# A change to a kernel

A Trainium2 kernel in Tile. Each change is traced through the code before it is run; then its result is given, and at the end why.

## The inputs

From the reference program:

~~~python
D_MODEL = 1024
BATCH = 1
SEQ = 1024
DEPTH = 2
EPS = 1e-6
ROPE_THETA = 10000.0
MASK_VALUE = -1e30
DN_HEADS = 4
DN_DK = 128
DN_DV = 128
DN_CONV = 4
DN_CHUNK = 64
SC_CHANNELS = 512
SC_CONV = 3
HG_HEADS = 4
HG_DK = 128
HG_DV = 128
HG_CHUNK = 64
SWA_PATTERNS = ((128, 1), (512, 4), (2048, 16))
SWA_HEADS = 4
SWA_DH = 128
FFN_HIDDEN = -(-8 * D_MODEL // (3 * 256)) * 256
DN_W = DN_HEADS * DN_DK
DN_VW = DN_HEADS * DN_DV
AB_SPLITS = (2 * DN_W + DN_VW, DN_VW, DN_HEADS, DN_HEADS, SC_CHANNELS, SC_CHANNELS, SC_CHANNELS)
AB_IN = sum(AB_SPLITS)
AB_OUT = DN_VW + SC_CHANNELS
HG_W = HG_HEADS * HG_DK
HG_VW = HG_HEADS * HG_DV
SWA_W = len(SWA_PATTERNS) * SWA_HEADS * SWA_DH
CD_SPLITS = (HG_W, HG_W, HG_VW, HG_VW, SWA_W, SWA_W, SWA_W)
CD_IN = sum(CD_SPLITS)
CD_OUT = HG_VW + SWA_HEADS * SWA_DH
N_EVEN = (DEPTH + 1) // 2
N_ODD = DEPTH // 2
kernel_name = 'hybrid_deltanet_shortconv_hgrn2_dilated_swa'
_drawn_inputs = setup_inputs
def setup_inputs(seed: int = 0) -> dict:
    key = jax.random.key(seed)
    keys = iter(jax.random.split(key, 24))
    f32 = jnp.float32
    def dense(shape, fan_in):
        return jax.random.normal(next(keys), shape, f32) * (fan_in ** -0.5)
    def gain(shape):
        return 1.0 + 0.02 * jax.random.normal(next(keys), shape, f32)
    x = jax.random.normal(next(keys), (BATCH, SEQ, D_MODEL), f32)
    norm_mix_g = gain((DEPTH, D_MODEL))
    norm_ffn_g = gain((DEPTH, D_MODEL))
    norm_final_g = gain((D_MODEL,))
    ab_w_in = dense((N_EVEN, D_MODEL, AB_IN), D_MODEL)
    dn_conv_w = dense((N_EVEN, DN_CONV, 2 * DN_W + DN_VW), DN_CONV)
    dn_a_log = jnp.log(jax.random.uniform(next(keys), (N_EVEN, DN_HEADS), f32, 1.0, 16.0))
    dt = jnp.exp(jax.random.uniform(next(keys), (N_EVEN, DN_HEADS), f32, math.log(1e-3), math.log(1e-1)))
    dn_dt_bias = dt + jnp.log(-jnp.expm1(-dt))
    dn_norm_g = gain((N_EVEN, DN_DV))
    sc_conv_w = dense((N_EVEN, SC_CONV, SC_CHANNELS), SC_CONV)
    ab_w_out = dense((N_EVEN, AB_OUT, D_MODEL), AB_OUT)
    cd_w_in = dense((N_ODD, D_MODEL, CD_IN), D_MODEL)
    hg_lower_bounds = 0.1 * jax.random.normal(next(keys), (N_ODD, HG_W), f32)
    hg_norm_g = gain((N_ODD, HG_DV))
    cd_w_out = dense((N_ODD, CD_OUT, D_MODEL), CD_OUT)
    ffn_w_gate = dense((DEPTH, D_MODEL, FFN_HIDDEN), D_MODEL)
    ffn_w_up = dense((DEPTH, D_MODEL, FFN_HIDDEN), D_MODEL)
    ffn_w_down = dense((DEPTH, FFN_HIDDEN, D_MODEL), FFN_HIDDEN)
    return {'x': x, 'norm_mix_g': norm_mix_g, 'norm_ffn_g': norm_ffn_g, 'norm_final_g': norm_final_g,
            'ab_w_in': ab_w_in, 'dn_conv_w': dn_conv_w, 'dn_a_log': dn_a_log, 'dn_dt_bias': dn_dt_bias,
            'dn_norm_g': dn_norm_g, 'sc_conv_w': sc_conv_w, 'ab_w_out': ab_w_out,
            'cd_w_in': cd_w_in, 'hg_lower_bounds': hg_lower_bounds, 'hg_norm_g': hg_norm_g,
            'cd_w_out': cd_w_out, 'ffn_w_gate': ffn_w_gate, 'ffn_w_up': ffn_w_up, 'ffn_w_down': ffn_w_down}
def setup_inputs(seed=0):
    import zlib
    import numpy as np
    out = dict(_drawn_inputs(seed))
    spreads = {}
    factors = {'norm_ffn_g': 3.262, 'norm_final_g': 2.998, 'dn_norm_g': 7.178, 'hg_norm_g': 8.0}
    for name, (base, spread) in spreads.items():
        noise = np.random.default_rng([zlib.crc32(name.encode()), seed]).standard_normal(out[name].shape)
        drawn = base * np.exp(spread * noise) if base else spread * noise
        out[name] = jnp.asarray(drawn.astype(out[name].dtype))
    for name, factor in factors.items():
        out[name] = (out[name] * factor).astype(out[name].dtype)
    return out
~~~

## The kernel

This version passes the check below. Parts that the changes do not touch are left out, as marked.

~~~python
from contextlib import ExitStack
import numpy as np
import concourse.bass as bass
import concourse.tile as tile
from concourse import mybir
from concourse._compat import with_exitstack
F32 = mybir.dt.float32
F32R = mybir.dt.float32r
I32 = mybir.dt.int32
AF = mybir.ActivationFunctionType
ALU = mybir.AluOpType
PSUM = bass.MemoryType.PSUM
DRAM = bass.MemoryType.DRAM
MULT, ADD, SUB, MAX, MIN = ALU.mult, ALU.add, ALU.subtract, ALU.max, ALU.min
P = 128
T_LEN = 1024
DM = 1024
KT = DM // P
NH = 2
HT = 512
ALL = slice(0, HT)
EPS = 1e-6
# ... lines 23 to 28 stand in the diff
LV_SMALL = (1, 2, 4, 8, 16)
CX = 3 * P + P + 96
def weight_chunks():
    n = [("ab", j) for j in range(16)] + [("abg", j) for j in range(12)] + [("abo", j) for j in range(8)]
    n += [("cd", j) for j in range(52)] + [("cdo", j) for j in range(8)]
    for layer in range(2):
        n += [("g", layer, f) for f in range(NF)] + [("u", layer, f) for f in range(NF)]
# ... lines 36 to 42 stand in the diff
    def pool(name, side="left", space=None):
        kw = {} if space is None else {"space": space}
        if space is None:
            kw["side"] = side
        if space is not DRAM:
            kw["reuse_waits"] = "tile"
        return tc.tile_pool(name=name, bufs=1, **kw)
    hnp = ctx.enter_context(pool("hnp"))
    ring = ctx.enter_context(pool("ring", side="right"))
    const = ctx.enter_context(pool("const", side="right"))
    ps = ctx.enter_context(pool("ps", space=PSUM))
    dr = ctx.enter_context(pool("dr", space=DRAM))
# ... lines 55 to 63 left out
    V.memset(onesn, 1.0 / DM)
# ... lines 65 to 67 left out
    def psg():
        return ps.tile([P, HT], F32, tag="g", name="psg", bufs=2)
    def psu():
        return ps.tile([P, HT], F32, tag="u", name="psu", bufs=3)
    def psm():
        return ps.tile([P, HT], F32, tag="m", name="psm", bufs=3)
    def split(hi, lo, src, eng=V):
        S.copy(hi, src)
        eng.tensor_tensor(lo, src, hi.bitcast(F32), op=SUB)
    def unit():
        return ring.tile([P, 2, DM], F32R, tag="w", name="w", bufs=4)
    def wload(*names):
        us = []
        for n in names:
            us.append(unit())
            raw = ring.tile([P, DM], F32, tag="raw", name="raw", bufs=2)
            dma(raw, w_all[W_AT[n]])
            split(us[-1][:, 0, :], us[-1][:, 1, :], raw)
        return us
    def wk(w, i):
        return tuple(w[i][:, z, :].rearrange("p (k c) -> p k c", k=KT) for z in range(2))
    def mm3(o, terms, first=True, last=True, **kw):
        n = len(terms)
        for i, (lh, ll, rh, rl) in enumerate(terms):
            T.matmul(o, lh, rh, start=first and i == 0, stop=False, **kw)
            T.matmul(o, lh, rl, start=False, stop=False, **kw)
            T.matmul(o, ll, rh, start=False, stop=last and i == n - 1, **kw)
    def hk(hn, z, k):
        return hn[k // KH][z][:, k % KH, :]
    def proj(w, hn, order=range(KT), o=None, first=True, last=True):
        o = psu() if o is None else o
        mm3(o, [(w[0][:, k, :], w[1][:, k, :], hk(hn, 0, k), hk(hn, 1, k)) for k in order], first, last)
        return o
    def quarter(pool_=None, name="hn"):
        p, n = (hnp, 8) if pool_ is None else (pool_, 6)
        return tuple(p.tile([P, KH, HT], F32R, tag="hn", name=name + "hl"[z], bufs=n) for z in range(2))
    hd = [[dr.tile([P, KT, HT], F32, name=f"hd{j}{i}") for i in range(NH)] for j in range(3)]
    cat = [[dr.tile([KT, P, HT], F32, name=f"cat{i}{j}") for j in range(NH)] for i in range(2)]
    class Trunk:
        def __init__(self, es):
            self.hp = es.enter_context(pool("trunk", side="right"))
            self.short = es.enter_context(ExitStack())
            self.p = self.short.enter_context(pool("tmp", side="right"))
            self.h = {}
            self.acc, self.sq = {}, {}
        def tmp(self, tag, shape=(HT,), bufs=1, dt=F32):
            return self.p.tile([P] + list(shape), dt, tag=tag, name=tag, bufs=bufs)
        def begin(self, half, src, ds=range(KT)):
            self.h[half] = [self.hp.tile([P, KH, HT], F32, tag=f"h{half}{i}", name=f"h{half}{i}", bufs=1)
                            for i in range(2)]
            self.load(half, src, ds)
        def load(self, half, src, ds):
            for d in ds:
# ... lines 121 to 137 stand in the diff
        def rms(self, half, cols=ALL, between=lambda: None):
            a = self.acc[half][:, cols]
            q = self.sq.pop(half)
            if cols.stop == HT:
                del self.acc[half]
            n = (cols.stop - cols.start) // P
            st = psm()
            for i, x in enumerate((a, q)):
                for j in range(n):
                    T.matmul(st[:, j:j + 1], x[:, j * P:(j + 1) * P], onesn, start=i + j == 0, stop=i == 1,
                             skip_group_check=True)
            v = self.tmp("v4", (4,), 2)[:, 0:n]
            V.tensor_scalar(v, st[:, 0:n], EPS, None, op0=ADD)
            r = self.tmp("r4", (4,), 2)[:, 0:n]
            G.tensor_tensor(r, v, mhalf[:, 0:n], op=ALU.pow)
            between()
            return r
        def spread(self, r):
            n = r.shape[1]
            pb = psm()[:, 0:n * P]
            for j in range(n):
                T.matmul(pb[:, j * P:(j + 1) * P], r[:, j:j + 1].to_broadcast([P, P]), ident, start=True, stop=True)
            return pb
        def save(self, half, d, dst):
            dma(dst[:, d, :], self.at(half, d))
        def scale(self, half, row, pb, ks=range(KT)):
            for k in ks:
                h = self.at(half, k)
                V.scalar_tensor_tensor(h, h, vec[:, row + k:row + k + 1], pb, op0=MULT, op1=MULT)
        def norm(self, half, row, dg=None):
            pb = self.spread(self.rms(half) if dg is None else dg)
            hn = [quarter(), quarter()]
            for k in range(KT):
                self.scale(half, row, pb, (k,))
                split(hk(hn, 0, k), hk(hn, 1, k), self.at(half, k))
            return hn
    def splits(q, src, ks=((0, 2), (2, 4)), eng=V):
        for a, b in ks:
            split(q[0][:, a:b, :], q[1][:, a:b, :], src[:, a:b, :], eng)
    def norm_first(tr, row, dg):
        pb = tr.spread(dg)
        b11, b21 = quarter(), quarter()
        for i, q in enumerate((b11, b21)):
            for k in (0, 2):
                tr.scale(0, row, pb, range(i * KH + k, i * KH + k + 2))
                splits(q, tr.h[0][i], ((k, k + 2),))
        return b11, b21
    class Up:
# ... lines 186 to 191 stand in the diff
            self.loads = 0
        def raw(self, kind, f, spare=False):
            t = self.left.tile([P, DM], F32, tag="spare", name="raw", bufs=1) if spare else \
                ring.tile([P, DM], F32, tag="raw", name="raw", bufs=2)
            dma(t, w_all[W_AT[kind, self.layer, f]])
            return t
        def take(self):
            self.n += 1
            i = self.n - 9
            return self.right.tile([P, 2, DM], F32R, tag=f"w{i % 6}", name="w", bufs=1) if i >= 0 and i % 6 < 2 else unit()
        def part(self, f, src, left, right, later=None, u=None):
            u = u or self.take()
            c = slice(0 if left else HT, DM)
            if later:
                S.copy(u[:, 0, c], src[:, c])
                later(lambda: V.tensor_tensor(u[:, 1, c], src[:, c], u[:, 0, c].bitcast(F32), op=SUB))
            else:
                split(u[:, 0, c], u[:, 1, c], src[:, c])
            self.named(f, u, left, right)
        def named(self, f, u, left, right):
            v = u.rearrange("p z (k c) -> p z k c", k=KT)
            for i, n in enumerate((left, right)):
                if n:
                    self.units[f][n] = tuple(v[:, z, i * KH:(i + 1) * KH] for z in range(2))
        def sums(self, a, b):
            s = self.left.tile([P, DM], F32, tag="s", name="ws", bufs=1)
            G.tensor_tensor(s[:, HT:], b[:, :HT], b[:, HT:], op=ADD)
            G.tensor_tensor(s[:, :HT], s[:, HT:], a[:, :HT], op=SUB)
            return s
        def part_a(self, f, a):
            self.part(f, a, "a11", "a12")
        def part_b(self, f, s):
            self.part(f, s, "s2", "s1")
        def part_c(self, f, a, b):
            G.tensor_tensor(b[:, :HT], a[:, :HT], b[:, :HT], op=SUB)
            self.part(f, b, "s3", "a22")
        def part_d(self, f, a, s):
            G.tensor_tensor(a[:, HT:], a[:, HT:], s[:, :HT], op=SUB)
            self.part(f, a, None, "s4")
        def weights(self, f):
            self.loads += 2
            a, b = self.raw("g", f, self.loads % 3 == 2), self.raw("u", f, self.loads % 3 == 0)
            self.part_a(f, a)
            s = self.sums(a, b)
            self.part_b(f, s)
            self.part_c(f, a, b)
            self.part_d(f, a, s)
        def prod(self, o, f, name, b, first=True, last=True):
            w = self.units[f][name]
            mm3(o, [(w[0][:, k, :], w[1][:, k, :], b[0][:, k, :], b[1][:, k, :]) for k in range(KH)], first, last,
                skip_group_check=True)
        def p1(self, f, b):
            self.x[f] = psu()
            self.prod(self.x[f], f, "a11", b)
        def p2(self, f, b, y):
            self.y[f] = y
            self.prod(y, f, "a12", b)
        def snap(self, f):
            g = self.g1[f] = self.gate()
            S.copy(g, self.x[f])
            return g
        def add11(self, f, g):
            V.tensor_tensor(g, g, self.y.pop(f), op=ADD)
# ... lines 255 to 268 stand in the diff
            S.copy(s, self.x[f])
        def p7(self, f, t3):
            self.prod(self.x[f], f, "s3", t3, first=False)
            c = self.c22[f] = self.kept(f >= 3, "c22")
            S.copy(c, self.x[f])
            V.tensor_tensor(c, c, self.z[f], op=ADD)
        def hidden(self):
            return self.right.tile([P, HT], F32, tag="hid", name="hid", bufs=4)
        def end(self, f, t4, b22):
            x, z = self.x.pop(f), self.z.pop(f)
            self.prod(x, f, "a22", t4, first=False)
# ... lines 280 to 285 stand in the diff
            V.tensor_tensor(h, self.u2.pop(f), z, op=ADD)
# ... lines 287 to 292 stand in the diff
            return todo[0]
        def run(self, tr, row, b11, b21, hx, close, left, right):
            E = mybir.EngineType
            with tc.manual_schedule(engines={E.PE, E.DVE, E.Activation, E.Pool}):
                b22, t3, t4 = self.turn(tr, row, b11, b21, hx, close, left, right)
            t1, t2 = self.t12
            self.weights(3)
            self.p7(2, t3)
            for f in range(3, NF):
                if f > 3:
                    self.weights(f)
# ... lines 304 to 316 stand in the diff
            xa = hx.tile([P, 2, DM], F32, tag="hn", name="xa", bufs=6)
            xu = hx.tile([P, 2, DM], F32R, tag="hn", name="xu", bufs=6)
            for i, kind in enumerate("gu"):
                dma(xa[:, i, :], w_all[W_AT[kind, self.layer, 1]])
            ga, sa = xa[:, 0, :], xa[:, 1, :]
            w2 = self.raw("g", 2, True)
            u0, g0 = (ring.tile([P, DM], F32, tag="raw", name="raw", bufs=2) for _ in range(2))
            dma(g0, w_all[W_AT["g", self.layer, 0]])
            dma(u0, w_all[W_AT["u", self.layer, 0]])
            V.tensor_tensor(sa[:, HT:], sa[:, :HT], sa[:, HT:], op=ADD)
            sub(V, sa[:, :HT], sa[:, HT:], ga[:, :HT])
            split(xu[:, 0, :], xu[:, 1, :], sa)
# ... lines 329 to 337 left out
            dg = tr.rms(1, between=low)
            self.p2(0, b21, psg())
            pb = tr.spread(dg)
            self.p1(1, b11)
            self.p2(1, b21, psg())
            self.p1(2, b11)
            self.p2(2, b21, psm())
            tr.short.close()
            self.snaps = left("snaps")
            (a0, b0), (a1, b1) = tr.h[0], tr.h[1]
            lo, hi = slice(0, 2), slice(2, 4)
            t1, b22 = quarter(name="t1"), quarter(name="b22")
            t2, t3, t4 = quarter(hx, "t2"), quarter(hx, "t3"), quarter(hx, "t4")
            self.t12 = t1, t2
            def comb(t, dst, x, y, between=lambda: None):
                for c in (lo, hi):
                    sub(V, dst[:, c, :], x[:, c, :], y[:, c, :])
                    high(t, dst, (c,))
                    if c is lo:
                        between()
            def high(t, src, cs=(lo, hi)):
                for c in cs:
                    S.copy(t[0][:, c, :], src[:, c, :])
            def rest(t, src):
                for c in (lo, hi):
                    sub(V, t[1][:, c, :], src[:, c, :], t[0][:, c, :].bitcast(F32))
# ... lines 364 to 371 left out
            u1 = self.raw("u", 1)
            tr.scale(1, row, pb, range(KH, KT))
            low = self.prepared(0, g0, None, "s4")
            low()
            u2 = self.raw("u", 2)
            sub(G, u1[:, :HT], ga[:, :HT], u1[:, :HT])
            rest(t1, a0)
            self.p5(0, t1, psm())
            self.p5(1, t1, psm())
            g.append(self.snap(1))
            comb(t2, a0, b1, a0)
            rest(t2, a0)
            self.add11(0, g[0])
            g.append(self.snap(2))
            high(b22, b1)
            V.tensor_tensor(sa[:, HT:], u2[:, :HT], u2[:, HT:], op=ADD)
# ... lines 388 to 392 left out
            comb(t3, a1, b1, a1, low)
            self.p6(1, t2)
            rest(t3, a1)
            self.p5(2, t1, psg())
            low = self.prepared(1, u1, "s3", "a22")
            comb(t4, b0, b0, a0, low)
            self.p6(2, t2)
            rest(t4, b0)
            rest(b22, b1)
            close()
            self.right = right("up")
            us = [self.take()]
            self.first = [self.hidden()]
            self.p7(0, t3)
            us.append(self.take())
            self.right.tile([P, 32], F32, name="pad")
            self.p7(1, t3)
            self.add11(1, g[1])
            self.gate11(0)
            self.gate11(1)
            low = self.prepared(1, s, None, "s4", us[0])
            low()
            low = self.prepared(2, u2, "s3", "a22", us[1])
            low()
            self.add11(2, g[2])
            self.part(2, w2, None, "s4")
            self.end(0, t4, b22)
            self.gate11(2)
# ... lines 421 to 489 stand in the diff
            if k // KH not in qs:
                qs[k // KH] = quarter()
            f = hp.tile([P, HT], F32, tag="m", name="cin", bufs=4 - layer)
            dma(f, cat_d[k])
            split(hk(qs, 0, k), hk(qs, 1, k), f)
        tr.begin(half, src)
        for d0 in range(0, KT, 2):
            w = wload((name, d0), (name, d0 + 1))
            for i in range(2):
                o = proj(wk(w, i), qs, order, psg() if i else psu())
                h = tr.at(half, d0 + i)
                V.tensor_tensor(h, h, o, op=ADD)
                tr.piece(half, d0 + i)
                tr.save(half, d0 + i, hd[2 * layer][half])
                yield
    def mixer_ab(hn, rb, hp, tr, first, second, close):
        scr_n = dr.tile([4, 32, 32, 32], F32, name="scr_n")
        scr_y = dr.tile([4, 32, 32, 32], F32, name="scr_y")
        scr_c = dr.tile([8, P, 4, CX], F32, name="scr_c")
        scr_d = dr.tile([4, 8, P], F32, name="scr_d")
        scr_z = dr.tile([NH, P, 4, HT], F32, name="scr_z")
        catd = cat[0]
        front = ExitStack()
        fp = front.enter_context(pool("front"))
        masks = fp.tile([P, 2, P], F32, name="masks")
        dma(masks.rearrange("p a b -> p (a b)"), c_f[:, C_TRI:C_RM])
# ... lines 516 to 518 left out
        wqk, wvz = first
        def lead(o, half, carry=None):
# ... lines 521 to 528 left out
        os3 = [proj(wk(wqk, 0), hn[0]), proj(wk(wqk, 1), hn[0])]
        r = tr.rms(0)
        os3.append(proj(wk(wvz, 0), hn[0], range(KH), last=False))
        pb = tr.spread(r)
        proj(wk(wvz, 0), hn[0], range(KH, KT), os3[2], first=False)
        second(0)
        S.copy(rb[0], pb)
        for which, o in enumerate(os3):
            early[0, which] = lead(o, 0)
        early[0, 3] = proj(wk(wvz, 1), hn[0])
# ... lines 539 to 545 left out
        with ExitStack() as es:
# ... lines 547 to 552 left out
            raw = fp.tile([P, KT, 8], F32, name="wba_raw")
# ... lines 554 to 557 left out
            def scalars():
                with ExitStack() as e2:
# ... lines 560 to 574 left out
                    t1, t2, t3, t4 = (bp.tile([P, 8, 4], F32, name=f"bt{i}") for i in range(4))
# ... lines 576 to 624 left out
            def short_conv(tick):
# ... lines 626 to 630 left out
                for hh in range(2):
                    wb = wload(("abg", 2 * hh), ("abg", 2 * hh + 1))
                    for i in range(2):
# ... lines 634 to 637 left out
                        for half in range(NH):
# ... lines 639 to 646 left out
                            for j in range(3):
                                src = cs[:, half * HT + j:half * HT + j + HT]
# ... lines 649 to 654 left out
                            ob = halves(wk(wb, i), half)
# ... lines 656 to 661 left out
            if True:
                ap_ = ea.enter_context(pool("apool", side="right"))
                def at(tag, shape=(HT,), bufs=2, p=ap_):
                    return p.tile([P] + list(shape), F32, tag=tag, name=tag, bufs=bufs)
                def conv_silu(h, which, w, half, carry, d):
# ... lines 667 to 673 left out
                    for j in range(4):
                        src = xp[:, j:j + HT]
# ... lines 676 to 741 left out
                def step(u, i):
                    k = plan.get(u, "AxBx")[i]
                    if k == "S":
                        next(sc_, None)
                    elif k in waiting and waiting[k]:
                        g = waiting[k].pop(0)
                        next(g, None)
                        if k == "A":
                            waiting["B"].append(g)
                for u in range(8):
# ... lines 752 to 766 left out
                    waiting["A"].append(chunk_mats(h, half, kk, v))
            def inverses():
# ... lines 769 to 783 left out
                with ExitStack() as e2:
# ... lines 785 to 813 left out
                    for i in range(2):
                        yts.append(xp_.tile([P, 4, P], F32, name=f"yt{i}"))
                        G.memset(yts[i], 0.0)
                        x64s.append(xp_.tile([64, 4, 64], F32, name=f"x64{i}"))
# ... lines 818 to 822 left out
            def delta(yd, xd, load_al, load_cx):
# ... lines 824 to 910 left out
                            V.scalar_tensor_tensor(sn[:, h, :], sp_[:, h, :], sca["gt"][:, c, h:h + 1],
                                                   p2[:, h * P:(h + 1) * P], op0=MULT, op1=ADD)
# ... lines 913 to 949 left out
                def levels(*fs):
                    fs = [(f, c) for f, c in fs if 0 <= c < 8]
# ... lines 952 to 989 left out
    def mixer_cd(hn, hp, second, close):
# ... lines 991 to 995 left out
        with ExitStack() as es:
# ... lines 997 to 1015 left out
            raw = vec[:, R_LB:R_LB + 4]
# ... lines 1017 to 1051 left out
            def hgrn(h, half, states):
# ... lines 1053 to 1079 left out
                def blocks(od, a, x):
# ... lines 1081 to 1144 left out
                last = half == NH - 1
# ... lines 1146 to 1188 left out
            def hgrn_gates():
                ws = [wload(("cd", 12 + 2 * i), ("cd", 13 + 2 * i)) for i in range(2)]
# ... lines 1191 to 1205 left out
            def swa_v(p, tick):
                w = wload(*(("cd", 40 + p * 4 + i) for i in range(4)))
                v = [u.rearrange("p z (k e) -> p z k e", k=2) for u in w]
                def part(o, tt, ks):
                    t = slice(tt % 4 * P, tt % 4 * P + P)
                    mm3(o, [(hk(hn[tt // 4], 0, k)[:, t], hk(hn[tt // 4], 1, k)[:, t], v[k // 2][:, 0, k % 2],
                             v[k // 2][:, 1, k % 2]) for k in ks], ks[0] == 0, ks[-1] == KT - 1)
# ... lines 1213 to 1258 left out
            class Attend:
# ... lines 1260 to 1264 left out
                def blocks(self, n):
# ... lines 1266 to 1319 left out
            def combine(h, g, ol, sums):
                t, st = [ol], [sums]
                for p in range(2):
                    a = tl(f"cm{p}", (4, 132))
                    dma(a[:, :, 0:P + 2],
                        scr_o[h, p, g * HT:(g + 1) * HT].rearrange("(j i) d -> i j d", i=P)[:, :, 0:P + 2])
                    t.append(a)
                    st.append(a[:, :, P:P + 2])
                yield
                mx, dn, w3, tmp = tl("mx", (4,)), tl("dn", (4,)), tl("w3", (3, 4)), tl("tmp4", (4,))
                V.tensor_tensor(mx, st[0][:, :, 0], st[1][:, :, 0], op=MIN)
                V.tensor_tensor(mx, mx, st[2][:, :, 0], op=MIN)
                for p in range(3):
                    V.tensor_tensor(w3[:, p, :], st[p][:, :, 0], mx, op=SUB)
                S.activation(w3, w3, AF.Exp, scale=-1.0)
                for p in range(3):
                    d = dn if p == 0 else tmp
                    V.tensor_tensor(d, w3[:, p, :], st[p][:, :, 1], op=MULT)
                    if p:
                        V.tensor_tensor(dn, dn, tmp, op=ADD)
                V.reciprocal(tmp, dn)
                for p in range(3):
                    V.tensor_tensor(w3[:, p, :], w3[:, p, :], tmp, op=MULT)
                    V.tensor_tensor(t[p][:, :, 0:P], t[p][:, :, 0:P],
                                    w3[:, p, :, None].to_broadcast([P, 4, P]), op=MULT)
                    if p:
                        V.tensor_tensor(t[0][:, :, 0:P], t[0][:, :, 0:P], t[p][:, :, 0:P], op=ADD)
                yield
                yield
                o = psu()
                for j in range(4):
                    T.transpose(o[:, j * P:(j + 1) * P], t[0][:, j, 0:P], ident)
                go = tl("sw", bufs=2)
                S.copy(go, o)
                dma(catd[g][4 + h], go)
# ... lines 1355 to 1426 left out
    tr = Trunk(es)
# ... lines 1428 to 1431 left out
    hn = [[quarter(), quarter()] for _ in range(NH)]
# ... lines 1433 to 1437 left out
        V.scalar_tensor_tensor(lo, x, g, hi.bitcast(F32), op0=MULT, op1=SUB)
    def second(step, r=[]):
# ... lines 1440 to 1448 left out
    def coming(name):
        u, raw = unit(), ring.tile([P, DM], F32, tag="raw", name="raw", bufs=2)
# ... lines 1451 to 1467 left out
    first = [[arrived(*w0)], []]
# ... lines 1469 to 1482 left out
    squares(0, range(5, KT))
    residual = x_t
    def finish(half, dg):
        pb = tr.spread(dg)
        for k in range(KT):
            tr.scale(half, R_FIN, pb, (k,))
            if k % 2:
                dma(out[half, k - 1:k + 1].rearrange("k p t -> p k t"), tr.h[half][k // KH][:, k % KH - 1:k % KH + 1, :])
    def gain(half, d, cols=ALL):
        h = tr.at(half, d)[:, cols]
        S.activation(h, h, AF.Copy, scale=vec[:, R_FIN + d:R_FIN + d + 1])
    def scaled(half, cols, pb):
        for a, b in ((0, 4), (4, 6), (6, 8)):
            h = tr.h[half][a // KH][:, a % KH:a % KH + b - a, cols]
            V.tensor_tensor(h, h, pb[:, None, :].to_broadcast([P, b - a, pb.shape[1]]), op=MULT)
            dma(out[half, a:b, :, cols].rearrange("k p t -> p k t"), h)
    for layer in range(2):
        if layer == 0:
            mixer_ab(hn, rb, hp, tr, first, second, es.close)
        else:
            dg1 = tr.rms(1)
            mes = ExitStack()
            hp = mes.enter_context(pool("mix"))
            mixer_cd(hn, hp, lambda: hn.append(tr.norm(1, R_MIX + KT, dg1)), es.close)
        es = ExitStack()
        tr = Trunk(es)
        row = R_FFN + layer * KT
        for half in range(NH):
            steps = out_proj(("abo", "cdo")[layer], cat[layer][half], tr, residual[half],
                             (4, 5, 6, 7, 0, 1, 2, 3), half, hp)
            for d, _ in enumerate(steps):
                if half == 1 and d == 1:
                    dg = tr.rms(0)
                if half == 1 and d == 2:
                    b1 = norm_first(tr, row, dg)
        mes.close()
        hes = ExitStack()
        with ExitStack() as fes:
            hx = hes.enter_context(pool("hx"))
            up = Up(layer, fes.enter_context(pool("sums")))
            up.run(tr, row, *b1, hx, es.close, lambda n: fes.enter_context(pool(n)),
                   lambda n: fes.enter_context(pool(n, side="right")))
        es = ExitStack()
        nxt = []
        with ExitStack() as fes:
            tr = Trunk(es)
            hr = fes.enter_context(pool("hr"))
            for half in range(NH):
# ... lines 1531 to 1550 stand in the diff
def shape_constants():
    i = np.arange(P)
    cf = np.zeros((P, C_END), np.float32)
    cf[:, C_ID:C_ID + P] = np.eye(P)
    cf[:, C_TRI:C_TRI + P] = i[:, None] <= i[None, :]
    cf[:, C_DM:C_DM + P] = np.where(i[:, None] <= i[None, :], 0.0, NEG)
    cf[:, C_DIA:C_DIA + 32] = (i % 32)[:, None] == np.arange(32)[None, :]
    cf[0:8, C_SEL:C_SEL + 8] = np.eye(8)
    cf[8:16, C_SEL:C_SEL + 8] = np.eye(8)
    cf[:, C_SWA:C_SWA + P] = np.where(i[None, :] >= i[:, None], 0.0, NEG)
    cf[:, C_SWA + P:C_SWA + 2 * P] = np.where(i[None, :] <= i[:, None], 0.0, NEG)
    same = (i[:, None] // 64) == (i[None, :] // 64)
    cf[:, C_SW2:C_SW2 + P] = np.where(same & (i[None, :] <= i[:, None]), 0.0, NEG)
    cf[:, C_RM:C_RM + HT] = (np.arange(HT) % P != 0)
    ci = np.zeros((P, 5, 32), np.int32)
    s, t = (i % 32)[:, None], np.arange(32)[None, :]
    for n, b in enumerate(LV_SMALL):
        ci[:, n, :] = (s // (2 * b) == t // (2 * b)) & (s % (2 * b) < b) & (t % (2 * b) >= b)
    inv = (10000.0 ** (-np.arange(64) * 2.0 / P)).astype(np.float32)
    ang = np.arange(T_LEN, dtype=np.float32)[None, :] * inv[:, None]
    c, sn = np.cos(ang.astype(np.float64)), np.sin(ang.astype(np.float64))
    rope = np.zeros((P, 2, T_LEN), np.float32)
    rope[:64, 0], rope[64:, 0] = c, c
    rope[:64, 1], rope[64:, 1] = -sn, sn
    return [cf, ci, rope]
def laid_out(i):
    def cols(w, n):
        return w.reshape(KT, P, n, P).transpose(2, 1, 0, 3).reshape(n, P, DM)
    ab, cd = i["ab_w_in"][0], i["cd_w_in"][0]
    cd = cols(cd, 52)
    for n, m in VGROUPS:
        cd[n:n + m] = cd[n:n + m].reshape(m, P, m, KT // m, P).transpose(2, 1, 3, 0, 4).reshape(m, P, DM)
    blocks = [cols(ab[:, :2048], 16), cols(ab[:, 2056:], 12), cols(i["ab_w_out"][0], 8),
              cd, cols(i["cd_w_out"][0], 8)]
    for layer in range(2):
# ... lines 1586 to 1595 stand in the diff
        "norm_mix_g", "norm_ffn_g", "norm_final_g", "dn_conv_w", "sc_conv_w", "dn_norm_g", "hg_norm_g",
# ... lines 1597 to 1603 stand in the diff
    from concourse.bass_utils import run_bass_kernel_spmd as _run
    nc = _bacc.Bacc("TRN2", target_bir_lowering=False, num_devices=1)
    arrays, args = {}, []
    for i, a in enumerate(laid_out({k: np.asarray(v) for k, v in inputs.items()})):
        arrays[f"in_{i}_dram"] = a
        args.append(nc.dram_tensor(f"in_{i}_dram", a.shape, mybir.dt.from_np(a.dtype), kind="ExternalInput").ap())
    args.append(nc.dram_tensor("out_0_dram", (NH, KT, P, HT), F32, kind="ExternalOutput").ap())
    with _tile.TileContext(nc) as tc:
        hybrid_trunk_kernel(tc, *args)
    r = _run(nc, [arrays], core_ids=[0])
    o = r.results[0]["out_0_dram"]
    return np.ascontiguousarray(o.transpose(0, 3, 1, 2)).reshape(1, T_LEN, DM)
~~~

## The check

Each version is built for the chip and then run in the instruction-level simulator with its race detector on. The run must end, and the outputs must be finite and agree with the reference within bounds. A version can fail by a data race, a semaphore race, a deadlock, NaN or inf, wrong values, a read of memory that it has not written, or a refusal by the build. The simulator fills memory that was never written with NaN and refuses most reads of bytes that still belong to an earlier tile. Tile gives a tile its slot at its first write; tiles of one tag take their slots in the order in which the code first writes them, while other ready work may be reordered; a deadlock over slots is found when the kernel is built. The race detector takes semaphore waits and drains, with what follows from them, as order. Queue order serves between TensorE's matmuls and transposes, except in the row-tile case below; on another engine it does not order a compute instruction's write after an earlier compute instruction's read, whatever the distance. It also counts as data races, when nothing orders them, two engines on one PSUM bank and 32-partition quadrant, reads included; two matmuls from different row tiles of one tiling mode into one bank and quadrant; and two Pool instructions in which different Q7 cores both read or both write the same 16 partitions, the cores being counted from each operand's start partition. A wait on an engine's compute instruction covers its earlier compute instructions. Most reads of SBUF or PSUM bytes last written under another tensor's name are refused, padding included.

## Change 1, to the kernel above

~~~diff
--- before.py
+++ after.py
@@ -23,6 +23,8 @@
 NEG = -1e30
 NF = 22
 KH = KT // 2
+ND = 4 * (NF // 2) * P
+SB = 256
 VGROUPS = ((8, 2), (10, 2), (40, 4), (44, 4), (48, 4))
 R_MIX, R_FFN, R_FIN, R_CONV, R_SC, R_DNG, R_HGG, R_LB, R_ADT, R_END = 0, 16, 32, 40, 88, 100, 101, 102, 106, 114
 C_ID, C_DIA, C_SEL, C_SWA, C_SW2, C_TRI, C_DM, C_RM, C_END = 0, 128, 160, 168, 424, 552, 680, 808, 1320
@@ -36,7 +38,7 @@
     return {k: i for i, k in enumerate(n)}
 W_AT = weight_chunks()
 @with_exitstack
-def hybrid_trunk_kernel(ctx: ExitStack, tc: tile.TileContext, x_t, w_all, w_four, w_down, w_ba, vecs, c_f, c_i, c_rope, out):
+def hybrid_trunk_kernel(ctx: ExitStack, tc: tile.TileContext, x_t, w_all, w_down, w_ba, vecs, c_f, c_i, c_rope, out):
     nc = tc.nc
     V, S, G, T = nc.vector, nc.scalar, nc.gpsimd, nc.tensor
     dma = nc.sync.dma_start
@@ -121,17 +123,18 @@
                 dma(self.at(half, d), src[:, d, :])
         def at(self, half, d):
             return self.h[half][d // KH][:, d % KH, :]
-        def piece(self, half, d, eng=None, cols=ALL):
+        def piece(self, half, d, eng=None, cols=ALL, n=None):
+            n = d if n is None else n
             src = self.at(half, d)[:, cols]
             if half not in self.acc:
                 self.acc[half] = self.tmp("acc", bufs=2)
             a = self.acc[half][:, cols]
-            if d == 0:
+            if n == 0:
                 S.activation(a, src, AF.Square)
                 return
             q = self.tmp("sq", bufs=2)[:, cols]
             S.activation(q, src, AF.Square)
-            if d == KT - 1:
+            if n == KT - 1:
                 self.sq[half] = q
             else:
                 (eng or G).tensor_tensor(a, a, q, op=ADD)
@@ -186,6 +189,9 @@
         def __init__(self, layer, left):
             self.layer, self.left, self.n = layer, left, 0
             self.hid = dr.tile([NH, NF, P, HT], F32, name=f"hid{layer}")
+            self.ts = dr.tile([4, NF // 2, P, HT], F32, name=f"ts{layer}")
+            self.sums_d = dr.tile([4, P, ND], F32, name=f"sd{layer}")
+            self.tiles, self.blocks = {}, 0
             self.units = {f: {} for f in range(NF)}
             self.x, self.y, self.z, self.u2, self.g1, self.c22 = {}, {}, {}, {}, {}, {}
             self.snaps = self.right = None
@@ -255,14 +261,16 @@
         def gate11(self, f):
             S.activation(self.g1[f], self.g1[f], AF.Silu)
         def gate(self):
-            return self.snaps.tile([P, HT], F32, tag="gt", name="gt", bufs=3)
+            return self.scratch("gt")
+        def scratch(self, name):
+            return self.snaps.tile([P, HT], F32, tag="kl", name=name, bufs=6)
         def p5(self, f, t1, z):
             self.z[f] = z
             self.prod(z, f, "s1", t1)
         def kept(self, left, name):
             if left:
-                return self.snaps.tile([P, HT], F32, tag="kl", name=name, bufs=3)
-            return self.right.tile([P, HT], F32, tag="kr", name=name, bufs=4)
+                return self.scratch(name)
+            return self.right.tile([P, HT], F32, tag="kr", name=name, bufs=2)
         def p6(self, f, t2):
             self.prod(self.x[f], f, "s2", t2, first=False)
             s = self.u2[f] = self.kept(f < 3, "u2")
@@ -280,6 +288,7 @@
             h = self.first.pop() if self.first else self.hidden()
             V.tensor_tensor(h, self.g1.pop(f), x, op=MULT)
             dma(self.hid[0, f], h)
+            self.tiles[f] = [h]
             self.prod(z, f, "s4", b22, first=False)
             del self.units[f]
             h = self.hidden()
@@ -287,6 +296,34 @@
             S.activation(h, h, AF.Silu)
             G.tensor_tensor(h, h, self.c22.pop(f), op=MULT)
             dma(self.hid[1, f], h)
+            self.tiles[f].append(h)
+        def combine(self, f):
+            h0, h1 = self.tiles.pop(f)
+            g = f - NF // 2
+            t = self.scratch("td")
+            if g < 0:
+                V.tensor_tensor(t, h1, h0, op=SUB)
+                dma(self.ts[0, f], t)
+                return
+            dma(t, self.ts[0, g])
+            t3, t4 = self.scratch("td"), self.scratch("td")
+            dma(t3, self.hid[1, g])
+            V.tensor_tensor(t, h1, t, op=SUB)
+            V.tensor_tensor(t3, h1, t3, op=SUB)
+            V.tensor_tensor(t4, h0, t, op=SUB)
+            for i, x in enumerate((t, t3, t4)):
+                dma(self.ts[i + 1, g], x)
+        def sums_down(self, upto):
+            while self.blocks < upto:
+                c = slice(self.blocks * SB, (self.blocks + 1) * SB)
+                a = self.right.tile([P, 4, SB], F32, tag="sd", name="sd", bufs=1)
+                dma(a, w_down[self.layer].rearrange("x y p n -> p (x y) n")[:, :, c])
+                V.tensor_tensor(a[:, 3], a[:, 2], a[:, 3], op=ADD)
+                V.tensor_tensor(a[:, 2], a[:, 0], a[:, 2], op=SUB)
+                V.tensor_tensor(a[:, 0], a[:, 3], a[:, 0], op=SUB)
+                V.tensor_tensor(a[:, 1], a[:, 1], a[:, 0], op=SUB)
+                dma(self.sums_d.rearrange("s p n -> p s n")[:, :, c], a)
+                self.blocks += 1
         def prepared(self, f, src, left, right, u=None):
             todo = []
             self.part(f, src, left, right, todo.append, u)
@@ -304,13 +341,19 @@
                 self.p1(f, b11)
                 self.p2(f, b21, psm())
                 g = self.snap(f)
+                if f == 3:
+                    self.combine(0)
+                    self.combine(1)
                 self.end(f - 1, t4, b22)
                 self.add11(f, g)
                 self.gate11(f)
                 self.p6(f, t2)
                 self.p5(f, t1, psg())
                 self.p7(f, t3)
+                self.combine(f - 1)
+                self.sums_down((f - 2) * (ND // SB) // (NF - 3))
             self.end(NF - 1, t4, b22)
+            self.combine(NF - 1)
         def turn(self, tr, row, b11, b21, hx, close, left, right):
             def sub(eng, dst, x, y):
                 eng.tensor_tensor(dst, x, y, op=SUB)
@@ -421,69 +464,88 @@
             self.end(1, t4, b22)
             self.loads = 2
             return b22, t3, t4
-    def down(layer, hid, tr, hx, hr, src, step, after):
-        slots = {}
-        kinds = iter("hhhhxxhhxxx" + "xhhxxxxxhhh")
+    def down(layer, up, tr, hx, hr, src, step, after):
+        NK = NF // 2
+        places = iter("hhhhxx" "hhxxxx" "hhhhxx" "hhxxxx" "hhhhxx" "hhxxxx" "xxhhhh")
+        x = [psu(), psm(), psm(), psm()]
+        z = [psg(), psg(), psu(), psu()]
         def weights(src, n):
             w = unit()
             raw = ring.tile([P, DM], F32, tag="raw", name="raw", bufs=2)
             dma(raw[:, 0:n], src)
             split(w[:, 0, 0:n], w[:, 1, 0:n], raw[:, 0:n])
             return w
-        def operand(half, i):
-            p, b = (hx, 6) if next(kinds) == "x" else (hnp, 8)
-            q = slots[half, i] = p.tile([P, KH, HT], F32R, tag="hn", name="hidq", bufs=b)
+        def operand(src, i):
+            n = min(2, NK - 2 * i)
+            p, b = (hx, 6) if next(places) == "x" else (hnp, 8)
+            q = p.tile([P, KH, HT], F32R, tag="hn", name="hidq", bufs=b)
             raw = hr.tile([P, 2, HT], F32, tag="hr", name="hr", bufs=2)
-            dma(raw, hid[half, 2 * i:2 * i + 2].rearrange("f p t -> p f t"))
-            split(q[:, 0:2, :], q[:, 2:4, :], raw)
-        def term(wh, wl, half, f, cols=ALL):
-            q = slots[half, f // 2]
-            return wh, wl, q[:, f % 2, cols], q[:, 2 + f % 2, cols]
-        def finish(half, d, o, cols=ALL):
+            dma(raw[:, 0:n], src[2 * i:2 * i + n].rearrange("f p t -> p f t"))
+            split(q[:, 0:n, :], q[:, 2:2 + n, :], raw[:, 0:n])
+            return q
+        def add(half, d, o, cols=ALL, done=True):
             h = tr.at(half, d)[:, cols]
             with tc.high_priority(offset=100):
                 V.tensor_tensor(h, h, o[:, cols], op=ADD)
-            after(half, d, cols)
-        def last(half, d, part):
+            if done:
+                after(half, d, cols)
+        def last(part, d):
             a, b = slice(0, HT // 2), slice(HT // 2, HT)
             with tc.manual_schedule(engines={mybir.EngineType.PE}):
                 oa, ob = psu(), psm()
-                part(oa, range(NF), a)
-                finish(half, d, oa, a)
-                part(ob, range(4), b)
-                r = tr.rms(half, a)
-                part(ob, range(4, 12), b)
-                scaled(half, a, tr.spread(r))
-                part(ob, range(12, NF), b)
-                finish(half, d, ob, b)
-                scaled(half, b, tr.spread(tr.rms(half, b)))
-        for half in range(NH):
-            os = [psu(), psg(), psu(), psg()]
-            for i in range(NF // 2):
-                operand(half, i)
-                w = weights(w_four[layer, i], DM)
-                v = w.rearrange("p z (f d c) -> p z f d c", f=2, d=4)
-                for d in range(4):
-                    mm3(os[d], [term(v[:, 0, f, d, :], v[:, 1, f, d, :], half, 2 * i + f) for f in range(2)],
-                        i == 0, i == NF // 2 - 1)
-                if i == NF // 4:
-                    tr.load(half, src[half], range(KT))
-                step(half, i)
-            for d in range(4):
-                finish(half, d, os[d])
-            for d in range(4, KT):
-                ws = [weights(w_down[layer, d - 4, :, f0 * P:min(f0 + 8, NF) * P], min(8, NF - f0) * P)
-                      for f0 in range(0, NF, 8)]
-                def part(o, fs, cols=ALL):
-                    mm3(o[:, cols], [term(ws[f // 8][:, 0, f % 8 * P:(f % 8 + 1) * P],
-                                          ws[f // 8][:, 1, f % 8 * P:(f % 8 + 1) * P], half, f, cols) for f in fs],
-                        fs[0] == 0, fs[-1] == NF - 1)
-                if (layer, half, d) == (1, 1, KT - 1):
-                    last(half, d, part)
+                part(oa, range(NK), a)
+                add(1, d, oa, a)
+                part(ob, range(3), b)
+                r = tr.rms(1, a)
+                part(ob, range(3, 7), b)
+                scaled(1, a, tr.spread(r))
+                part(ob, range(7, NK), b)
+                add(1, d, ob, b)
+                scaled(1, b, tr.spread(tr.rms(1, b)))
+        def s1_done(q):
+            if layer == 1 and q == 3:
+                add(1, q, z[q], done=False)
+        def s3_done(q):
+            add(1, q + 4, x[q], done=False)
+            add(1, q + 4, z[q])
+        wd, sd = w_down[layer], up.sums_d
+        b1, b2 = slice(0, NK), slice(NK, NF)
+        products = (
+            (wd[0, 0], up.hid[0, b1], x, True, lambda q: add(0, q, x[q], done=False)),
+            (wd[0, 1], up.hid[0, b2], z, True, lambda q: add(0, q, z[q])),
+            (sd[3], up.ts[0], z, True, s1_done),
+            (sd[0], up.ts[1], x, False, lambda q: add(1, q, x[q], done=False)),
+            (sd[2], up.ts[2], x, False, s3_done),
+            (wd[1, 1], up.ts[3], x, False, lambda q: add(0, q + 4, x[q])),
+            (sd[1], up.hid[1, b2], z, False, lambda q: add(1, q, z[q])))
+        ops = {0: [operand(products[0][1], i) for i in range(6)]}
+        for n, (w_src, _, banks, new, then) in enumerate(products):
+            ops[n + 1] = []
+            ws = {}
+            def at(t):
+                if t // 8 not in ws:
+                    m = min(DM, ND - t // 8 * DM)
+                    ws[t // 8] = weights(w_src[:, t // 8 * DM:t // 8 * DM + m], m)
+                return ws[t // 8], slice(t % 8 * P, (t % 8 + 1) * P)
+            for q in range(4):
+                def part(o, ks, cols=ALL, first=new):
+                    for k in ks:
+                        w, c = at(q * NK + k)
+                        b = ops[n][k // 2]
+                        mm3(o[:, cols], [(w[:, 0, c], w[:, 1, c], b[:, k % 2, cols], b[:, 2 + k % 2, cols])],
+                            first and k == 0, k == NK - 1, skip_group_check=True)
+                        t = q * NK + k
+                        if t % 7 == 3 and t < 42 and n + 1 < len(products):
+                            ops[n + 1].append(operand(products[n + 1][1], t // 7))
+                if (layer, n, q) == (1, len(products) - 1, 3):
+                    last(lambda o, ks, cols: part(o, ks, cols, True), q)
                     continue
-                o = psu() if d % 2 else psm()
-                part(o, range(NF))
-                finish(half, d, o)
+                part(banks[q], range(NK))
+                if n < 4 and q % 2 == 0:
+                    tr.load(n // 2, src[n // 2], range(n % 2 * KH + q, n % 2 * KH + q + 2))
+                then(q)
+                if n == len(products) - 1:
+                    step(q)
     def out_proj(name, cat_d, tr, src, order, half, hp):
         qs = {}
         for k in order:
@@ -1531,20 +1593,20 @@
                 tr.begin(half, None, ())
             def after(half, d, cols):
                 with tc.high_priority(offset=100):
-                    tr.piece(half, d, cols=cols)
+                    tr.piece(half, d, cols=cols, n=(d + half * KH) % KT)
                 if layer == 0:
                     tr.save(half, d, hd[1][half])
                 elif half == 1:
                     gain(half, d, cols)
-            def step(half, i):
-                if half == 1 and i == 1:
+            def step(q):
+                if q == 0:
                     nxt.append(tr.rms(0))
-                if half == 1 and i == NF // 2 - 1:
+                if q == 1:
                     if layer == 0:
                         nxt.append(tr.norm(0, R_MIX + KT, nxt.pop()))
                     else:
                         finish(0, nxt.pop())
-            down(layer, up.hid, tr, hx, hr, hd[2 * layer], step, after)
+            down(layer, up, tr, hx, hr, hd[2 * layer], step, after)
         hes.close()
         hn, residual = nxt, hd[1]
     es.close()
@@ -1586,10 +1648,8 @@
         blocks += [cols(i["ffn_w_gate"][layer], NF), cols(i["ffn_w_up"][layer], NF)]
     w_all = np.concatenate(blocks, axis=0)
     down = i["ffn_w_down"]
-    w_four = np.ascontiguousarray(down.reshape(2, NF // 2, 2, P, 2, 4 * P)[..., 0, :].transpose(0, 1, 3, 2, 4)).reshape(
-        2, NF // 2, P, DM)
-    w_down = np.ascontiguousarray(down.reshape(2, NF, P, KT, P).transpose(0, 3, 2, 1, 4)[:, 4:]).reshape(
-        2, 4, P, NF * P)
+    w_down = np.ascontiguousarray(down.reshape(2, 2, NF // 2, P, 2, 4, P).transpose(0, 4, 1, 3, 5, 2, 6)).reshape(
+        2, 2, 2, P, ND)
     x_t = np.ascontiguousarray(i["x"][0].reshape(NH, HT, KT, P).transpose(0, 3, 2, 1))
     w_ba = np.ascontiguousarray(ab[:, 2048:2056].reshape(KT, P, 8).transpose(1, 0, 2))
     rows = np.concatenate([i[n].reshape(-1, P) for n in (
@@ -1597,7 +1657,7 @@
         "hg_lower_bounds")], axis=0)
     adt = np.concatenate([i["dn_a_log"][0], i["dn_dt_bias"][0]])
     vecs = np.concatenate([rows.T, np.broadcast_to(adt, (P, 8))], axis=1)
-    return [x_t, w_all, w_four, w_down, w_ba, np.ascontiguousarray(vecs)] + shape_constants()
+    return [x_t, w_all, w_down, w_ba, np.ascontiguousarray(vecs)] + shape_constants()
 def kernel(**inputs):
     import concourse.bacc as _bacc
     import concourse.tile as _tile
~~~

### Trace

1. Inventory, in diff order.
 - Constants: ND = 4*11*128 = 5632, SB = 256. `w_four` leaves the signature.
 - `piece` gains an ordinal `n` that separates order from `d`.
 - `Up.__init__` adds DRAM `ts` [4,11,P,HT], `sums_d` [4,P,ND], `tiles`, `blocks`.
 - `gate` and left `kept` share tag "kl" with 6 slots (was "gt" 3 plus "kl" 3); "kr" goes from 4 to 2.
 - `end` remembers its two "hid" tiles; `combine` and `sums_down` (tag "sd") are new; `run` calls them.
 - `down` is rewritten as seven block products over eight PSUM banks, with new operand placement, `last`, and callbacks.
 - `after` passes `n` to `tr.piece`, and `step` changes arguments. `w_down` gets a new layout and the argument list shrinks.

2. Host layout. Axes of the reshape are layer, f block, f, p, d block, q, c; `transpose(0, 4, 1, 3, 5, 2, 6)` gives layer, d block, f block, p, q, f, c. So `wd[i,j]` is the weight for output block i and hidden block j, with tile t = q*11+k at column t*128, as `at(q * NK + k)` reads it. `laid_out` returns eight arrays and `out` makes nine; the signature has nine in the same order.

3. Weight sums. With a0..a3 = A11, A12, A21, A22: a3 = A21+A22 (S1), a2 = A11-A21 (S3), a0 = S1-A11 (S2), a1 = A12-S2 (S4). Each line reads a value not yet overwritten, or the one just made, as needed. `sums_d` holds S2, S4, S3, S1.

4. Hidden sums. B_jk is hidden block j, time half k. f<11: t = B12-B11 = T1 into `ts[0]`. f≥11: T2 = B22-T1, T3 = B22-B12, t4 = B21-T2, the negative of the usual T4. Is the sign absorbed? Product 5 adds A22*t4 to x, and U3 - A22*T4 = U3 + A22*t4, so yes.

5. Products against banks. 0: x = A11B11, added to (0,q). 1: z = A12B21, added to (0,q), finishing C11. 2: z = S1T1 with a new start. 3: x += S2T2, added to (1,q). 4: x += S3T3; x and z added to (1,q+4), finishing C22. 5: x += A22t4, added to (0,q+4), finishing C21. 6: z += S4B22, added to (1,q), finishing C12. For layer 1, q=3, `last` uses fresh banks, so z[3] must enter elsewhere: `s1_done` adds it at product 2. The algebra closes.

6. Accumulation bits. Products 3 to 6 pass `new` False, so no start. Each of x and z is a whole 2 KiB bank. The Trainium skill's PSUM page says a matmul without the first flag accumulates where the bit is set and that VectorE does not touch the bits. The bits were set by the earlier product in that bank, and nothing else starts there while the tile lives. `last` passes first True for oa and ob, and `first and k == 0` starts ob only in `range(3)`; k=10 ends it.

7. PSUM slots. x takes u1, m3; z takes g2, u2: all 8 banks. Does `step` need a bank while all are held? It runs only at n=6, after x's last reader `add(0, q + 4, x[q])`. Then st of `rms(0)` takes a freed m bank; oa takes a freed u bank; ob, st and pb share three m banks, with earlier pb readers on VectorE depending on nothing later. No cycle appears.

8. Operand slots. During product n, six tiles of n and six of n+1 live. Letters: 4h2x, 2h4x, 4h2x, 2h4x, 4h2x, 2h4x, then 2x4h. Adjacent sums are always 6h and 6x, against 8 and 6. Calls come at t = 3, 10, 17, 24, 31, 38, that is i = 0..5. In layer 0 `tr.norm(0, ...)` at n=6 needs four h slots while product 6 holds four: exactly 8. Tile i=5 has n=1 and writes planes 0 and 2; k=10 reads planes 0 and 2. Nothing unwritten is read.

9. Weight units. Chunks 0..4 are 1024 wide and chunk 5 is 512; t=43 reads columns 384:512 of it. `last` holds chunks 4 and 5, two of four slots. Chunk 5 is first loaded inside the manual section, which fixes TensorE only.

10. Loading residuals. n=0: half 0 d 0,1 at q=0 and 2,3 at q=2; n=1: d 4..7; n=2 and 3 the same for half 1. `tr.load` precedes `then(q)`. `s1_done` at q=3 reads (1,3), loaded at q=2. Product 4's d 4..7 came in at n=3.

11. Norm sums. Half 0 completes d 0..7 in order, n=d. Half 1 completes 4..7 then 0..3, and `(d + half * KH) % KT` gives 0..7. The first creates acc and the eighth sets `sq`. Two acc slots serve both halves. Half 0's final sq is held until `rms(0)`; the second sq slot cycles through the Pool add. In `last`, `add(1, 3, oa, a)` stores the half-width sq before `rms(1, a)`, and acc is deleted only at stop 512.

12. Tag "kl". In `turn`: g1[0..2] and u2[0..2], six. `end(0)` and `end(1)` free four. At f=3: g1[3], td, td fit. In the late loop, live are g1[f], c22[f] and three td, then g1[f+1]: six. `end(f)` frees two before c22[f+1]. Each waits only on earlier code.

13. Tag "kr" at 2: c22[0] and c22[1] in `turn`, both ended there. c22[2] follows, then u2[3] after `end(2)`, then u2[4] after `end(3)`. Two suffice.

14. Tag "hid" at 4: f=0 and f=1 fill it. Would `end(2)` starve? `combine(0)` and `combine(1)` stand before it at `if f == 3`. Later `combine(f - 1)` precedes the next `end`. All of 0..21 are combined, 21 after the loop.

15. `sums_down`: f=3 gives 22//19 = 1, f=12 gives 11, f=21 gives 22, all of 5632/256. Space: sd is 4096 bytes, and kr gives back 2*2048 = 4096; kl stays at 6*2048. The pools do not grow.

16. DRAM reads. `dma(t, self.ts[0, g])` and `dma(t3, self.hid[1, g])` read what iterations eleven earlier wrote into the same tiles; `sd[...]` reads blocks all issued before `down`. The Trainium skill says queue placement does not order such DMAs, only completion waits; Tile derives those from the accesses to tiles. The in-place subtractions overlap exactly, all start at partition 0, and PSUM is read one operand at a time in `add`.

17. Weighing. No fault followed. Rounding grows modestly through extra sums, but each operand is still split into high and low parts. The riskiest new access is x accumulating across products 0, 3, 4 and 5 with VectorE reads between; the tile dependences and `skip_group_check=True` close it. Forecast: the version should pass, with a residual doubt over tight slots (8 of 8 hnp, 6 of 6 hx).

Verdict before the run: it passes the check (chance of passing: 86 in 100).

### Result

The version passed the check. It also gave the right result on a Trainium2 chip.

## Why change 1 passed

A near version read memory that it had not written, or went out of bounds:

~~~text
RuntimeError: Attempt to read data for sbuf tensor h00_7813 (id: 899) accessed memory that's potentially conflicting with
  - w_7475 (line 207, id: 865)
  - w_7626 (line 207, id: 883)
~~~

From that version to this one:

~~~diff
--- before.py
+++ after.py
@@ -542,8 +542,7 @@
                     continue
                 part(banks[q], range(NK))
+                if n < 4 and q % 2 == 0:
+                    tr.load(n // 2, src[n // 2], range(n % 2 * KH + q, n % 2 * KH + q + 2))
                 then(q)
-                if n == 0 and q == 0:
-                    for half in range(NH):
-                        tr.load(half, src[half], range(KT))
                 if n == len(products) - 1:
                     step(q)
~~~

The easiest place to break is the first use of the residual tiles. `tr.begin(half, None, ())` names `h00` without loading it, and its pool opens after the pools of `Up` have closed, so its bytes may still hold tiles from there. The first reader is `add(0, q, x[q], done=False)`, which `then(q)` calls at n = 0, q = 0; it adds into `tr.at(0, 0)`, a slice of `h00`.

The version that passed writes d 0 and 1 on the line before, with `tr.load(n // 2, ...)`. The other pairs follow the same way: half 0 gets d 2, 3 at q = 2 and d 4 to 7 in product 1; half 1 gets its eight in products 2 and 3, each ahead of its first `add`.

The near version called `then(q)` first and loaded both halves after it. The add therefore read `h00` before any write. The message names `h00_7813` as read and `w_7475` and `w_7626` as the older owners. Likely these are the "w" tiles that `take` draws from `self.right`, since the "up" pool closed before the new `Trunk`; the message does not give the pool. The rule, most reads of bytes that still belong to an earlier tile are refused, comes from the check, and the message shows it for this read. Order in the code decides it: Tile cannot make a read wait for a load written after it.

The trace in hindsight. The forecast was right. Step 10 decided it: "`tr.load` precedes `then(q)`", with the pairs of d counted for each product; the near version's run shows that exact order to matter. Step 16 is false in "iterations eleven earlier wrote": `ts[0, 0]` and `ts[0, 1]` are both written in iteration f = 3, by `combine(0)` and `combine(1)`, and read at f = 12 and f = 13, nine and ten later, while `hid[1, 0]` and `hid[1, 1]` are written in `turn`, before the loop. The conclusion there stands. The tight slots left in doubt in step 17 (8 of 8, 6 of 6) are settled by the build and the run, and the growth of rounding, a guess there, by the check and the chip's result.

To carry over. When a loop is reordered so that results are added into tiles that were only named, check for each tile that its load stands in the code before the first add that reads it, above all when its pool takes over the bytes of a closed one.
